# Rework of the kernel's tail: last MoE block folded into the final PSUM sums, and the last layer norm's scale and shift shared with GpSimd

A Trainium2 kernel in raw Bass, reviewed for correctness before it was run.

## The reference

~~~python
import functools
import jax, jax.numpy as jnp
from jax import lax
import numpy as np
D_MODEL = 1024
BATCH = 1
SEQ = 256
DEPTH = 1
DEC_BATCH = 8
DEC_SEQ = 1
PAST_LEN = 1024
PAGE_SIZE = 128
N_HEADS = 16
N_KV_HEADS = 2
HEAD_DIM = 64
GROUP = N_HEADS // N_KV_HEADS
WINDOW = 128
ATTN_W = N_HEADS * HEAD_DIM
KV_W = N_KV_HEADS * HEAD_DIM
D_RNN = 1280
N_RNN_BLOCKS = 10
RNN_BLOCK = D_RNN // N_RNN_BLOCKS
CONV_W = 4
LRU_C = 8.0
N_EXPERTS = 32
TOP_K = 4
D_FF = 1024
SWIGLU_LIMIT = 7.0
SWIGLU_ALPHA = 1.702
MOE_BLOCK = 128
LN_EPS = 1e-5
DEEPNORM_ALPHA = (2 * DEPTH) ** 0.25
DEEPNORM_BETA = (8 * DEPTH) ** -0.25
PROJ_SPLITS = [ATTN_W, KV_W, KV_W, D_RNN, D_RNN, D_MODEL, D_MODEL]
PROJ_W = sum(PROJ_SPLITS)
kernel_name = "hybrid_swa_rglru_moe_deepnorm_step"
def layer_norm(x, g, b):
    xf = x.astype(jnp.float32)
    mu = jnp.mean(xf, axis=-1, keepdims=True)
    var = jnp.mean(jnp.square(xf - mu), axis=-1, keepdims=True)
    return ((xf - mu) * lax.rsqrt(var + LN_EPS) * g + b).astype(x.dtype)
def alibi_slopes():
    h = jnp.arange(1, N_HEADS + 1, dtype=jnp.float32)
    return (2.0 ** (-8.0 * h / N_HEADS)).reshape(N_KV_HEADS, GROUP)
def window_attention(q, k, v, q_pos, k_pos, sinks):
    scale = HEAD_DIM ** -0.5
    scores = jnp.einsum('bnqhgd,bnshd->bnhgqs', q, k,
                        preferred_element_type=jnp.float32) * scale
    dist = (q_pos[:, :, None] - k_pos[:, None, :])
    valid = (dist >= 0) & (dist < WINDOW) & (k_pos[:, None, :] >= 0)
    slopes = alibi_slopes()[None, None, :, :, None, None]
    logits = scores - slopes * dist.astype(jnp.float32)[None, :, None, None]
    logits = jnp.where(valid[None, :, None, None], logits, -jnp.inf)
    sink = sinks.astype(jnp.float32).reshape(N_KV_HEADS, GROUP)[None, None, :, :, None, None]
    m = jnp.maximum(jnp.max(logits, axis=-1, keepdims=True), sink)
    p = jnp.exp(logits - m)
    denom = jnp.sum(p, axis=-1, keepdims=True) + jnp.exp(sink - m)
    probs = (p / denom).astype(v.dtype)
    return jnp.einsum('bnhgqs,bnshd->bnqhgd', probs, v)
def prompt_attend(q, k, v, sinks, cache_len):
    B, S = q.shape[:2]
    nb = S // WINDOW
    qb = q.reshape(B, nb, WINDOW, N_KV_HEADS, GROUP, HEAD_DIM)
    def band(t):
        tb = t.reshape(B, nb, WINDOW, N_KV_HEADS, HEAD_DIM)
        prev = jnp.pad(tb[:, :-1], ((0, 0), (1, 0), (0, 0), (0, 0), (0, 0)))
        return jnp.concatenate([prev, tb], axis=2)
    pos = jnp.arange(S, dtype=jnp.int32).reshape(nb, WINDOW)
    kpos = jnp.concatenate([pos - WINDOW, pos], axis=1)
    o = window_attention(qb, band(k), band(v), pos, kpos, sinks)
    return o.reshape(B, S, ATTN_W), k[:, S - cache_len:], v[:, S - cache_len:]
def sample_attend(q, k, v, sinks, ck, cv):
    B, T = q.shape[:2]
    cw = ck.shape[1]
    keys = jnp.concatenate([ck.astype(k.dtype), k], axis=1)
    vals = jnp.concatenate([cv.astype(v.dtype), v], axis=1)
    qpos = PAST_LEN + jnp.arange(T, dtype=jnp.int32)
    kpos = PAST_LEN - cw + jnp.arange(cw + T, dtype=jnp.int32)
    o = window_attention(q.reshape(B, 1, T, N_KV_HEADS, GROUP, HEAD_DIM),
                         keys[:, None], vals[:, None], qpos[None], kpos[None], sinks)
    return o.reshape(B, T, ATTN_W), keys[:, -cw:], vals[:, -cw:]
def rglru_branch(xr, conv_buf, h0, conv_w, conv_b, wa, ba, wx, bx, lam):
    B, T, _ = xr.shape
    xp = jnp.concatenate([conv_buf.astype(xr.dtype), xr], axis=1)
    xc = conv_b + xp[:, 0:T] * conv_w[0]
    for j in range(1, CONV_W):
        xc = xc + xp[:, j:j + T] * conv_w[j]
    new_buf = xp[:, T:]
    xcb = xc.reshape(B, T, N_RNN_BLOCKS, RNN_BLOCK)
    r = jax.nn.sigmoid(jnp.einsum('btnc,ncd->btnd', xcb, wa).reshape(B, T, D_RNN) + ba)
    i = jax.nn.sigmoid(jnp.einsum('btnc,ncd->btnd', xcb, wx).reshape(B, T, D_RNN) + bx)
    log_a = (-LRU_C * jax.nn.softplus(-lam.astype(jnp.float32))) * r.astype(jnp.float32)
    a = jnp.exp(log_a)
    b = jnp.sqrt(-jnp.expm1(2.0 * log_a)) * (i * xc).astype(jnp.float32)
    def step(h, ab):
        a_t, b_t = ab
        h = a_t * h + b_t
        return h, h
    h_last, hs = lax.scan(step, h0.astype(jnp.float32), (a.swapaxes(0, 1), b.swapaxes(0, 1)))
    return hs.swapaxes(0, 1).astype(xr.dtype), new_buf, h_last
def temporal_block(x, p, attend, conv_buf, h0):
    B, T, _ = x.shape
    proj = x @ p['w_in']
    offs = list(np.cumsum(PROJ_SPLITS)[:-1])
    q, k, v, xr, yr, ga, gb = jnp.split(proj, offs, axis=-1)
    q = q.reshape(B, T, N_HEADS, HEAD_DIM)
    k = k.reshape(B, T, N_KV_HEADS, HEAD_DIM)
    v = v.reshape(B, T, N_KV_HEADS, HEAD_DIM)
    o_attn, nk, nv = attend(q, k, v, p['attn_sinks'])
    y_rnn, new_buf, h_last = rglru_branch(xr, conv_buf, h0, p['conv_w'], p['conv_b'],
                                          p['rg_wa'], p['rg_ba'], p['rg_wx'], p['rg_bx'],
                                          p['rg_lambda'])
    y_rnn = y_rnn * jax.nn.gelu(yr)
    merged = (jax.nn.sigmoid(ga) * (o_attn @ p['w_attn_out'])
              + jax.nn.sigmoid(gb) * (y_rnn @ p['w_rnn_out']))
    return merged @ p['w_out'], nk, nv, new_buf, h_last
def moe(x, w_router, b_router, w_up, b_up, w_down, b_down):
    B, T, D = x.shape
    xt = x.reshape(-1, D)
    n_tok = xt.shape[0]
    logits = (xt @ w_router + b_router).astype(jnp.float32)
    top_v, top_i = lax.top_k(logits, TOP_K)
    gate = jax.nn.softmax(top_v, axis=-1)
    n = n_tok * TOP_K
    flat_e = top_i.reshape(-1).astype(jnp.int32)
    flat_tok = jnp.arange(n, dtype=jnp.int32) // TOP_K
    flat_g = gate.reshape(-1)
    order = jnp.argsort(flat_e)
    se = flat_e[order]
    counts = jnp.zeros((N_EXPERTS,), jnp.int32).at[flat_e].add(1)
    padded = (counts + MOE_BLOCK - 1) // MOE_BLOCK * MOE_BLOCK
    pad_end = jnp.cumsum(padded)
    pad_start = pad_end - padded
    start = jnp.cumsum(counts) - counts
    dest = pad_start[se] + jnp.arange(n, dtype=jnp.int32) - start[se]
    nb = -(-(n + N_EXPERTS * (MOE_BLOCK - 1)) // MOE_BLOCK)
    rows = nb * MOE_BLOCK
    row_tok = jnp.full((rows,), n_tok, jnp.int32).at[dest].set(flat_tok[order])
    row_g = jnp.zeros((rows,), jnp.float32).at[dest].set(flat_g[order])
    block_e = jnp.minimum(
        jnp.searchsorted(pad_end, jnp.arange(nb, dtype=jnp.int32) * MOE_BLOCK, side='right'),
        N_EXPERTS - 1).astype(jnp.int32)
    x_pad = jnp.concatenate([xt, jnp.zeros((1, D), xt.dtype)], axis=0)
    xb = x_pad[row_tok].reshape(nb, MOE_BLOCK, D)
    def expert_block(args):
        xblk, e = args
        h = xblk @ w_up[e] + b_up[e]
        glu, lin = h[:, :D_FF], h[:, D_FF:]
        glu = jnp.minimum(glu, SWIGLU_LIMIT)
        lin = jnp.clip(lin, -SWIGLU_LIMIT, SWIGLU_LIMIT)
        act = glu * jax.nn.sigmoid(SWIGLU_ALPHA * glu) * (lin + 1.0)
        return act @ w_down[e] + b_down[e]
    yb = lax.map(expert_block, (xb, block_e)).reshape(rows, D)
    y = jnp.zeros((n_tok + 1, D), jnp.float32).at[row_tok].add(
        yb.astype(jnp.float32) * row_g[:, None])[:n_tok]
    return y.astype(x.dtype).reshape(B, T, D)
def setup_inputs(seed: int = 0) -> dict:
    key = jax.random.key(seed)
    ks = jax.random.split(key, 28)
    f32 = jnp.float32
    def nrm(k, shape, s):
        return jax.random.normal(k, shape, f32) * s
    cw = min(WINDOW, PAST_LEN)
    beta = DEEPNORM_BETA
    col_scale = jnp.concatenate([
        jnp.ones((ATTN_W + KV_W,), f32), jnp.full((KV_W,), beta, f32),
        jnp.ones((2 * D_RNN + 2 * D_MODEL,), f32)])
    u = jax.random.uniform(ks[14], (DEPTH, D_RNN), f32, 0.9, 0.999)
    s = u ** (1.0 / LRU_C)
    return {
        "x_prompt": nrm(ks[0], (BATCH, SEQ, D_MODEL), 1.0),
        "x_sample": nrm(ks[1], (DEC_BATCH, DEC_SEQ, D_MODEL), 1.0),
        "cache_k": nrm(ks[2], (DEPTH, DEC_BATCH, cw, N_KV_HEADS, HEAD_DIM), 1.0),
        "cache_v": nrm(ks[3], (DEPTH, DEC_BATCH, cw, N_KV_HEADS, HEAD_DIM), beta),
        "state_conv": nrm(ks[4], (DEPTH, DEC_BATCH, CONV_W - 1, D_RNN), 1.0),
        "state_h": nrm(ks[5], (DEPTH, DEC_BATCH, D_RNN), 0.5),
        "w_in": nrm(ks[6], (DEPTH, D_MODEL, PROJ_W), D_MODEL ** -0.5) * col_scale,
        "attn_sinks": nrm(ks[7], (DEPTH, N_HEADS), 0.5),
        "conv_w": nrm(ks[8], (DEPTH, CONV_W, D_RNN), CONV_W ** -0.5),
        "conv_b": nrm(ks[9], (DEPTH, D_RNN), 0.02),
        "rg_wa": nrm(ks[10], (DEPTH, N_RNN_BLOCKS, RNN_BLOCK, RNN_BLOCK), RNN_BLOCK ** -0.5),
        "rg_ba": nrm(ks[11], (DEPTH, D_RNN), 0.02),
        "rg_wx": nrm(ks[12], (DEPTH, N_RNN_BLOCKS, RNN_BLOCK, RNN_BLOCK), RNN_BLOCK ** -0.5),
        "rg_bx": nrm(ks[13], (DEPTH, D_RNN), 0.02),
        "rg_lambda": jnp.log(s) - jnp.log1p(-s),
        "w_attn_out": nrm(ks[15], (DEPTH, ATTN_W, D_MODEL), beta * ATTN_W ** -0.5),
        "w_rnn_out": nrm(ks[16], (DEPTH, D_RNN, D_MODEL), beta * D_RNN ** -0.5),
        "w_out": nrm(ks[17], (DEPTH, D_MODEL, D_MODEL), beta * D_MODEL ** -0.5),
        "ln1_g": 1.0 + nrm(ks[18], (DEPTH, D_MODEL), 0.02),
        "ln1_b": nrm(ks[19], (DEPTH, D_MODEL), 0.02),
        "w_router": nrm(ks[20], (DEPTH, D_MODEL, N_EXPERTS), D_MODEL ** -0.5),
        "b_router": nrm(ks[21], (DEPTH, N_EXPERTS), 0.01),
        "w_up": nrm(ks[22], (DEPTH, N_EXPERTS, D_MODEL, 2 * D_FF), beta * D_MODEL ** -0.5),
        "b_up": nrm(ks[23], (DEPTH, N_EXPERTS, 2 * D_FF), 0.02),
        "w_down": nrm(ks[24], (DEPTH, N_EXPERTS, D_FF, D_MODEL), beta * D_FF ** -0.5),
        "b_down": nrm(ks[25], (DEPTH, N_EXPERTS, D_MODEL), 0.02),
        "ln2_g": 1.0 + nrm(ks[26], (DEPTH, D_MODEL), 0.02),
        "ln2_b": nrm(ks[27], (DEPTH, D_MODEL), 0.02),
    }
def reference(x_prompt, x_sample, cache_k, cache_v, state_conv, state_h,
              w_in, attn_sinks, conv_w, conv_b, rg_wa, rg_ba, rg_wx, rg_bx, rg_lambda,
              w_attn_out, w_rnn_out, w_out, ln1_g, ln1_b,
              w_router, b_router, w_up, b_up, w_down, b_down, ln2_g, ln2_b):
    cw = cache_k.shape[2]
    xp, xs = x_prompt, x_sample
    Bp, Bs = xp.shape[0], xs.shape[0]
    nk_p, nv_p, nc_p, nh_p = [], [], [], []
    nk_s, nv_s, nc_s, nh_s = [], [], [], []
    for l in range(DEPTH):
        p = {
            'w_in': w_in[l], 'attn_sinks': attn_sinks[l], 'conv_w': conv_w[l], 'conv_b': conv_b[l],
            'rg_wa': rg_wa[l], 'rg_ba': rg_ba[l], 'rg_wx': rg_wx[l], 'rg_bx': rg_bx[l],
            'rg_lambda': rg_lambda[l], 'w_attn_out': w_attn_out[l], 'w_rnn_out': w_rnn_out[l],
            'w_out': w_out[l],
        }
        moe_l = functools.partial(moe, w_router=w_router[l], b_router=b_router[l], w_up=w_up[l],
                                  b_up=b_up[l], w_down=w_down[l], b_down=b_down[l])
        mix_p, k_p, v_p, c_p, h_p = temporal_block(
            xp, p, functools.partial(prompt_attend, cache_len=cw),
            jnp.zeros((Bp, CONV_W - 1, D_RNN), xp.dtype), jnp.zeros((Bp, D_RNN), jnp.float32))
        xp = layer_norm(DEEPNORM_ALPHA * xp + mix_p, ln1_g[l], ln1_b[l])
        xp = layer_norm(DEEPNORM_ALPHA * xp + moe_l(xp), ln2_g[l], ln2_b[l])
        mix_s, k_s, v_s, c_s, h_s = temporal_block(
            xs, p, functools.partial(sample_attend, ck=cache_k[l], cv=cache_v[l]),
            state_conv[l], state_h[l])
        xs = layer_norm(DEEPNORM_ALPHA * xs + mix_s, ln1_g[l], ln1_b[l])
        xs = layer_norm(DEEPNORM_ALPHA * xs + moe_l(xs), ln2_g[l], ln2_b[l])
        nk_p.append(k_p); nv_p.append(v_p); nc_p.append(c_p); nh_p.append(h_p)
        nk_s.append(k_s); nv_s.append(v_s); nc_s.append(c_s); nh_s.append(h_s)
    return (xp, xs,
            jnp.stack(nk_p), jnp.stack(nv_p), jnp.stack(nc_p), jnp.stack(nh_p),
            jnp.stack(nk_s), jnp.stack(nv_s), jnp.stack(nc_s), jnp.stack(nh_s))
_drawn_inputs = setup_inputs
def setup_inputs(seed=0):
    import zlib
    import numpy as np
    out = dict(_drawn_inputs(seed))
    spreads = {}
    factors = {'attn_sinks': 27.454,
     'rg_ba': 8.0,
     'rg_bx': 7.831,
     'b_router': 22.554,
     'b_up': 8.0,
     'b_down': 6.308,
     'ln2_g': 7.78,
     'ln2_b': 8.695}
    for name, (base, spread) in spreads.items():
        noise = np.random.default_rng([zlib.crc32(name.encode()), seed]).standard_normal(out[name].shape)
        drawn = base * np.exp(spread * noise) if base else spread * noise
        out[name] = __import__('jax').numpy.asarray(drawn.astype(out[name].dtype))
    for name, factor in factors.items():
        out[name] = (out[name] * factor).astype(out[name].dtype)
    return out
~~~

## The kernel before

This version passed the check below.

Parts that the change does not touch are left out, as marked.

~~~python
from contextlib import ExitStack
import numpy as np
import concourse.bass as bass
from concourse import mybir
F32 = mybir.dt.float32
F32R = mybir.dt.float32r
I32 = mybir.dt.int32
ALU = mybir.AluOpType
ACT = mybir.ActivationFunctionType
AX = mybir.AxisListType
P = 128
D = 1024
SEQ, DECB = 256, 8
T = SEQ + DECB
KD = D // P
TILES = [(0, 128), (128, 128), (256, 8)]
NH, NKV, HD = 16, 2, 64
GROUP = NH // NKV
WIN = 128
KVW = NKV * HD
DR = 1280
RT = DR // P
CONV = 4
NE, TOPK, DFF = 32, 4, 1024
FT = 2 * DFF // P
LIMIT, SALPHA = 7.0, 1.702
ALPHA = 2.0 ** 0.25
EPS = 1e-5
PROJ = D + 2 * KVW + 2 * DR + 2 * D
CAP = 64
N_OUT = 11
CHAIN = 16
MAXOVER = 16
NB = NE + MAXOVER
NCOL = NB + 2
BIG = 4096.0
INVALID = 1e30
RING = 6
SLOT = 2048
SPLITS = 4
UPC = 8
NG = 4
ON_POOL = (2, 6, 10)
ON_DVE = tuple(i for i in range(12) if i not in ON_POOL)
C_ID, C_STACK, C_TRI, C_IOTA, C_DIST = 0, 128, 192, 320, 448
C_TDIST = C_DIST + 512
C_SLOPE = C_TDIST + 128
C_OV = C_SLOPE + 1
C_EIDX = C_OV + MAXOVER
C_W = C_EIDX + 1
# ... lines 51 to 108 left out
def build(nc, a):
    chunks, tiles, order, NPC = plan()
    NCH = len(chunks)
    CH_AO, CH_RO, CH_OUT, CH_LN, CH_BUP = NPC, NPC + 4, NPC + 12, NPC + 16, NPC + 17
    NT1 = len(tiles)
    N_GATES = max(n for n in range(NT1) if tiles[n][0] == "i") + 1
# ... lines 115 to 117 left out
    with ExitStack() as whole:
        def sb(name, shape, dt=F32, scope=whole):
            return scope.enter_context(nc.sbuf_tensor(name, shape, dt))
        def sem(name):
            return whole.enter_context(nc.semaphore(name))
        bank = [whole.enter_context(nc.psum_tensor(f"bank{i}", [P, 512], F32)) for i in range(8)]
# ... lines 124 to 308 left out
        gated_turned = sem("gated_turned")
        gt_ready = sem("gt_ready")
        xh_ready = sem("xh_ready")
        xl_ready = sem("xl_ready")
        xg_ready = sem("xg_ready")
        split_free = sem("split_free")
        hi_ready = sem("hi_ready")
        lo_ready = sem("lo_ready")
        lo_pool_ready = sem("lo_pool_ready")
        up_taken = sem("up_taken")
        hT_done = sem("hT_done")
        hT_taken = sem("hT_taken")
        glu_ready = sem("glu_ready")
        lin_ready = sem("lin_ready")
        sig_ready = sem("sig_ready")
        at_ready = sem("at_ready")
        y_ready = sem("y_ready")
        combined = sem("combined")
        added = sem("added")
        y_cleared = sem("y_cleared")
        final_done = sem("final_done")
        var2_ready = sem("var2_ready")
        sd2_ready = sem("sd2_ready")
        biases_loaded = sem("biases_loaded")
        fin_ready = sem("fin_ready")
        def slot(c):
            return raw[:, c % RING, :]
        def loads(c):
            return sum(2 if chunks[x][0] == "ln1" else 1 for x in range(c % RING, min(c + 1, NCH), RING)) \
                + sum(2 if (x - NCH) % 12 < UPC else 1 for x in range(NCH, c + 1) if x % RING == c % RING)
        def chunk_ready(e, c):
            e.wait_ge(loaded[c % RING], 16 * loads(c))
        def low_ready(e, i, b):
            if i in ON_POOL:
                e.wait_ge(lo_pool_ready, b * len(ON_POOL) + (ON_POOL.index(i) + 1))
            else:
                e.wait_ge(lo_ready, b * len(ON_DVE) + (ON_DVE.index(i) + 1))
        TURN_TO = (0, 1, 6, 7, 0)
        LOGITS = (5, 4, 1)
        CBANK = (6, 7)
        LOADED0 = [16 * loads(NCH + i) for i in range(12)]
        PER_BLOCK = [16 * (loads(NCH + i + 12) - loads(NCH + i)) for i in range(12)]
        block = whole.enter_context(nc.Block())
        @block.sync
        def _(sp):
            win = flat("w_in").rearrange("(k p) n -> p k n", p=P)
            wao = flat("w_attn_out").rearrange("(k p) n -> p k n", p=P)
            wro = flat("w_rnn_out").rearrange("(k p) n -> p k n", p=P)
            wout = flat("w_out").rearrange("(k p) n -> p k n", p=P)
            w_up = a["w_up"].rearrange("l e d (h j n) -> (l e d) h j n", h=2, j=NG)
            w_down = a["w_down"].rearrange("l e d n -> (l e d) n")
            def used(c):
                if c < NPC:
                    sp.wait_ge(tile_done, max(n for n in range(NT1) if tiles[n][2] == c) + 1)
                elif c < CH_RO:
                    sp.wait_ge(out_done, 2 * (c - CH_AO) + 2)
                elif c < CH_OUT:
                    sp.wait_ge(out_done, 8 + c - CH_RO + 1)
                elif c < CH_LN:
                    sp.wait_ge(mix_done, 3)
                elif c == CH_LN:
                    sp.wait_ge(x1_ready, 3)
                else:
                    sp.wait_ge(table_done, 2)
            sp.dma_start(const[:, :], a["consts"]).then_inc(s_const, 16)
            for t in range(2):
                sp.dma_start(xtok[:, t, :], a["x_prompt"][0, t * P:(t + 1) * P, :]).then_inc(s_x, 16)
            sp.dma_start(xtok[0:DECB, 2, :], a["x_sample"][:, 0, :]).then_inc(s_x, 16)
            for c, (kind, at0) in enumerate(chunks):
                if c >= RING:
# ... lines 379 to 390 left out
                elif kind == "ln1":
                    pieces = [(slot(c)[:, 0:D], a["ln1_g"].partition_broadcast(P)),
                              (slot(c)[:, D:2 * D], a["ln1_b"].partition_broadcast(P))]
                else:
                    pieces = [(slot(c)[0:NE, :], flat("b_up"))]
                for dst, src in pieces:
                    sp.dma_start(dst, src).then_inc(loaded[c % RING], 16)
            def moe_chunk(i, row0):
                c = NCH + i
                if i < UPC:
                    j, half = i // 2, i % 2
                    for h in range(2):
                        src = w_up[bass.ds(row0 + half * 512, 512), h, j, :].rearrange("(k p) n -> p k n", p=P)
                        dst = slot(c).rearrange("p (k h n) -> p k h n", k=4, h=2)[:, :, h, :]
                        sp.dma_start(dst, src).then_inc(loaded[c % RING], 16)
                    return
                src = w_down[bass.ds(row0 + (i - UPC) * 256, 256), :].rearrange("(k p) n -> p k n", p=P)
                dst = slot(c).rearrange("p (k n) -> p k n", k=2)
                sp.dma_start(dst, src).then_inc(loaded[c % RING], 16)
            for i in range(12):
                if i < RING:
                    used(NCH + i - RING)
                else:
                    low_ready(sp, i - RING, 0)
                moe_chunk(i, 0)
            sp.wait_ge(table_ready, 1)
            blocks = sp.value_load(tablei[0:1, NB:NB + 1], min_val=NE, max_val=NB)
            with sp.Fori(1, blocks) as b:
                e = sp.value_load(tablei[0:1, bass.ds(b, 1)], min_val=0, max_val=NE - 1)
                row0 = e * D
                before = b - 1
                for i in range(12):
                    if i < RING:
                        low_ready(sp, 12 + i - RING, before)
                    else:
                        low_ready(sp, i - RING, b)
                    moe_chunk(i, row0)
            sp.wait_ge(split_free, blocks * 12 + (SPLITS + UPC - 12))
            sp.dma_start(ln2[:, 0:D], a["ln2_g"].partition_broadcast(P)).then_inc(loaded[NCH % RING], 16)
            sp.dma_start(ln2[:, D:2 * D], a["ln2_b"].partition_broadcast(P)).then_inc(loaded[NCH % RING], 16)
            sp.dma_start(bdown, flat("b_down")).then_inc(biases_loaded, 16)
            for t, (t0, n) in enumerate(TILES):
                sp.wait_ge(fin_ready, t + 1)
                dst = a["o_yp"][0, t0:t0 + n, :] if t < 2 else a["o_ys"][:, 0, :]
                sp.dma_start(dst, xtok[0:n, t, :]).then_inc(y_out, 16)
            sp.wait_ge(y_out, 48)
        @block.gpsimd
        def _(pool):
            pool.dma_start(a["o_ks"][0, :, 0:WIN - 1], a["cache_k"][0, :, 1:WIN]).then_inc(s_out, 16)
            pool.dma_start(a["o_vs"][0, :, 0:WIN - 1], a["cache_v"][0, :, 1:WIN]).then_inc(s_out, 16)
            pool.dma_start(a["o_cs"][0, :, 0:2], a["state_conv"][0, :, 1:3]).then_inc(s_out, 16)
            pool.wait_ge(kv_ready, 3)
            pool.wait_ge(s_cache, 32)
            pool.dma_start(kc[P - 1:P, :, :], kv8[:, 0:1, :]).then_inc(s_new, 16)
            pool.dma_start(vc[P - 1:P, :, :], kv8[:, 1:2, :]).then_inc(s_new, 16)
            kvo = lambda name: a[name][0, :, WIN - 1, :, :].rearrange("b g d -> b (g d)")
            pool.dma_start(kvo("o_ks"), kv8[:, 0, :]).then_inc(s_out, 16)
            pool.dma_start(kvo("o_vs"), kv8[:, 1, :]).then_inc(s_out, 16)
            pool.dma_start(a["o_kp"][0, 0].rearrange("s g d -> s (g d)"), ktok[:, :]).then_inc(s_out, 16)
            pool.dma_start(a["o_vp"][0, 0].rearrange("s g d -> s (g d)"), vtok[:, 1, :]).then_inc(s_out, 16)
            pool.wait_ge(rows_ready, 3)
            pool.dma_start(a["o_cp"][0, 0], rows[0:3, :]).then_inc(s_out, 16)
            pool.dma_start(a["o_hp"][0], rows[3:4, :]).then_inc(s_out, 16)
            pool.dma_start(a["o_cs"][0, :, 2, :], rows[4:12, :]).then_inc(s_out, 16)
            pool.dma_start(a["o_hs"][0], rows[12:20, :]).then_inc(s_out, 16)
            pool.wait_ge(s_out, 16 * N_OUT)
            pool.wait_ge(table_ready, 1)
            blocks = pool.value_load(tablei[0:1, NB:NB + 1], min_val=NE, max_val=NB)
            with pool.Fori(0, blocks) as b:
                for i in ON_POOL:
                    pool.wait_ge(hi_ready, b * 12 + (i + 1))
                    pool.tensor_tensor(lo[:, i % SPLITS, :], slot(NCH + i), hi[:, i % SPLITS, :].bitcast(F32),
                                       ALU.subtract).then_inc(lo_pool_ready, 1)
        @block.scalar
        def _(act):
            r0 = 0
            for name in ("conv_w", "conv_b", "rg_ba", "rg_bx", "rg_lambda"):
                src = a[name][0].rearrange("j (t p) -> (j t) p", p=P) if name == "conv_w" \
                    else a[name][0].rearrange("(t p) -> t p", p=P)
                n = 40 if name == "conv_w" else RT
                act.dma_start(parr[r0:r0 + n, :], src).then_inc(s_par, 16)
                r0 += n
            act.dma_start(statr[0:24, :], a["state_conv"][0].rearrange("b j c -> (b j) c")).then_inc(s_par, 16)
            act.dma_start(statr[24:32, :], a["state_h"][0]).then_inc(s_par, 16)
            act.dma_start(sink[:, :], a["attn_sinks"].partition_broadcast(P)).then_inc(s_misc, 16)
            act.dma_start(sinkc[:, :], a["attn_sinks"].rearrange("l h -> h l")).then_inc(s_misc, 16)
            act.dma_start(kc[0:P - 1, :, :], a["cache_k"][0, :, 1:WIN].rearrange("b w g d -> w b (g d)"))\
                .then_inc(s_cache, 16)
            act.dma_start(vc[0:P - 1, :, :], a["cache_v"][0, :, 1:WIN].rearrange("b w g d -> w b (g d)"))\
                .then_inc(s_cache, 16)
            act.dma_start(wr[:, :, :], flat("w_router").rearrange("(k p) e -> p k e", p=P)).then_inc(s_bd, 16)
            act.dma_start(brb[:, :], a["b_router"].partition_broadcast(P)).then_inc(s_bd, 16)
            def turned_x(g, frm, ready, done):
                act.wait_ge(ready, g + 1)
                if g < 4:
                    t, d0 = g // 2, 4 * (g % 2)
                    act.activation(xT[:, d0:d0 + 4, t * P:(t + 1) * P],
                                   bank[frm][:, :].rearrange("p (d n) -> p d n", d=4), ACT.Copy).then_inc(done, 1)
                else:
                    act.activation(xT[:, :, SEQ:T], bank[frm][:, 0:64].rearrange("p (d n) -> p d n", d=KD),
                                   ACT.Copy).then_inc(done, 1)
            for g in range(5):
                turned_x(g, g, x_turned, xT_ready)
# ... lines 494 to 499 left out
            for what, n in order:
                if what == "tile":
# ... lines 502 to 504 left out
                    if name == "kv":
                        ins = act.activation((kT if idx == 0 else vT)[:, :], ps, ACT.Copy)
                    elif name == "q":
                        ins = act.activation(qT[:, idx, :], ps, ACT.Copy, scale=HD ** -0.5)
# ... lines 509 to 517 left out
                    else:
                        ins = act.activation({"yr": yr, "ga": ga, "gb": gb}[name][:, idx, :], ps, ACT.Copy)
                    ins.then_inc(tile_evac, 1)
                elif what == "kvturn":
                    act.wait_ge(lam_in, 1)
# ... lines 523 to 592 left out
            for g, (c0, w) in enumerate(((0, 512), (512, 512), (1024, 256))):
                act.wait_ge(pack_turned, g + 1)
                act.activation(rows[:, c0:c0 + w], bank[5 + g][0:20, 0:w], ACT.Copy).then_inc(rows_ready, 1)
            def root(t, ready, done):
                n = TILES[t][1]
                act.wait_ge(ready, t + 1)
                act.activation(sd[0:n, t:t + 1], mv[0:n, t, 1:2], ACT.Sqrt, bias=epsc[0:n, :]).then_inc(done, 1)
            def exponentials(t):
                n = TILES[t][1]
# ... lines 602 to 604 left out
            for t, (_, n) in enumerate(TILES):
                root(t, var_ready, sd_ready)
                for g in ((0, 1), (2, 3), (4,))[t]:
                    turned_x(g, TURN_TO[g], x1_turned, x1T_ready)
                act.activation(xh[0:n, t, :], xtok[0:n, t, :], ACT.Copy).then_inc(xh_ready, 1)
                if t == 1:
                    exponentials(0)
# ... lines 612 to 622 left out
            def take_gather(count):
                act.wait_ge(gathered, count)
                for h in range(2):
                    ins = act.activation(gx[:, h * 512:(h + 1) * 512], bank[6 + h][:, :], ACT.Copy)
                ins.then_inc(gx_ready, 1)
            def take_turned(count):
                act.wait_ge(gx_turned, count)
                for h in range(2):
                    ins = act.activation(xg[:, 4 * h:4 * h + 4, :],
                                         bank[6 + h][:, :].rearrange("p (d n) -> p d n", d=4), ACT.Copy)
                ins.then_inc(xg_ready, 1)
            def take_gt(count):
                act.wait_ge(gated_turned, count)
                act.activation(gt[:, :], bank[7][:, 0:T], ACT.Copy).then_inc(gt_ready, 1)
            def take_y(before):
                act.wait_ge(split_free, before * 12 + SPLITS)
                for j in range(2):
                    act.activation(ysb[:, j * 512:(j + 1) * 512], bank[4 + j][:, :], ACT.Copy).then_inc(y_ready, 1)
            take_gather(1)
            take_turned(1)
# ... lines 643 to 681 left out
        def _(pe):
            pe.wait_ge(s_const, 16)
            pe.wait_ge(s_x, 48)
            def turn_x(g, to, done):
                if g < 4:
                    t, d0 = g // 2, 4 * (g % 2)
# ... lines 688 to 690 left out
                else:
                    for d in range(KD):
                        last = pe.transpose(bank[to][:, d * 8:d * 8 + 8], xtok[0:DECB, 2, d * P:(d + 1) * P],
                                            ident[0:DECB, 0:DECB])
                last.then_inc(done, 1)
            for g in range(5):
                turn_x(g, g, x_turned)
# ... lines 698 to 718 left out
            def weigh(h):
# ... lines 720 to 726 left out
                pe.matmul(o[:, HD:P], pT[:, h % 2, P:2 * P], vv(0), start=True, stop=False)
                pe.matmul(o[:, HD:P], pT[:, h % 2, 2 * P:3 * P], vv(1), start=False, stop=True).then_inc(pv_done, 1)
            seen = set()
            for what, n in order:
                if what == "tile":
# ... lines 732 to 737 left out
                    if name in ("r", "i"):
                        pe.wait_ge(conv_ready, idx + 1 if name == "r" else RT)
                        last = pe.matmul(bank[n % 4][:, 0:T], slot(c)[:, idx * P:(idx + 1) * P], xc[:, idx, :],
                                         start=True, stop=True)
# ... lines 742 to 747 left out
                elif what == "parturn":
                    pe.wait_ge(s_par, 16 * 7)
                    pe.transpose(bank[5][:, 0:80], parr[:, :], ident[0:80, 0:80]).then_inc(par_turned, 1)
                    for k in range(RT):
                        last = pe.transpose(bank[6][:, k * 32:(k + 1) * 32], statr[:, k * P:(k + 1) * P],
                                            ident[0:32, 0:32])
                    last.then_inc(par_turned, 1)
                elif what == "kvturn":
# ... lines 756 to 760 left out
                    pe.transpose(bank[7][0:DECB, 0:P], kT[:, SEQ:T], ident)
                    pe.transpose(bank[7][0:DECB, P:2 * P], vT[:, SEQ:T], ident).then_inc(kv_turned, 1)
                elif what == "step":
                    if n == 0:
# ... lines 765 to 880 left out
            pe.matmul(bank[7][0:NE, 8:9], const[0:NE, C_TRI:C_TRI + NE], ov[:, 1:2], start=True, stop=True)
            pe.matmul(bank[7][0:1, 16:17], ov[:, 1:2], ones[0:NE, 0:1], start=True, stop=True).then_inc(start_done, 1)
            pe.wait_ge(route_ready, 3)
            for t, (t0, n) in enumerate(TILES):
# ... lines 885 to 917 left out
            def turn_gates():
                for t, (t0, n) in enumerate(TILES):
                    last = pe.transpose(bank[7][:, t0:t0 + n], gated[0:n, t, :], ident[0:n, 0:n])
                last.then_inc(gated_turned, 1)
            def combine(tiles_, added_before):
                for d in tiles_:
                    if d >= 2:
                        pe.wait_ge(added, added_before + (d - 1))
                    pe.matmul(bank[CBANK[d % 2]][:, 0:T], ysb[:, d * P:(d + 1) * P], gt[:, :], start=True, stop=True)\
                        .then_inc(combined, 1)
# ... lines 928 to 936 left out
            with pe.Fori(0, blocks) as b:
# ... lines 938 to 966 left out
                def turn_up(j):
                    pe.wait_ge(up_taken, b * NG + (j + 1))
                    pe.wait_ge(hT_taken, b * NG + (j + 1))
                    for f in range(4):
                        last = pe.transpose(bank[2 + j % 2][:, f * P:(f + 1) * P], hsb[:, j % 2, f * P:(f + 1) * P],
                                            ident)
                    last.then_inc(hT_done, 1)
                pe.wait_ge(xg_ready, b + 1)
# ... lines 975 to 981 left out
                pe.wait_ge(y_ready, b * 2 + 2)
                combine((0, 1), b * 8)
                up(3)
                combine((2,), b * 8)
                up(4)
                turn_up(1)
                combine((3, 4), b * 8)
                up(5)
                combine((5, 6), b * 8)
                up(6)
                turn_up(2)
                combine((7,), b * 8)
                pe.wait_ge(onehot_ready, b + 2)
                pe.wait_ge(added, b * 8 + 7)
                gather(0)
                up(7)
                pe.wait_ge(added, b * 8 + 8)
                gather(1)
                turn_up(3)
                down(8)
                turn_gathered(b + 2)
                down(9)
                down(10)
                down(11)
            pe.wait_ge(gated_ready, blocks + 1)
            pe.wait_ge(xg_ready, blocks + 1)
            turn_gates()
            pe.wait_ge(gt_ready, blocks + 1)
            pe.wait_ge(y_ready, blocks * 2 + 2)
            combine(range(KD), blocks * 8)
            pe.wait_ge(biases_loaded, 16)
            pe.wait_ge(added, blocks * 8 + 8)
            for t, (t0, n) in enumerate(TILES):
                for h in range(2):
                    o = bank[2 * t + h][0:n, :]
                    pe.matmul(o, gateT[:, t0:t0 + n], bdown[:, h * 512:(h + 1) * 512], start=True, stop=False)
                    for j in range(4):
                        last = pe.matmul(o[:, j * P:(j + 1) * P], yT[:, 4 * h + j, t0:t0 + n], ident,
                                         start=False, stop=j == 3)
                last.then_inc(final_done, 1)
        @block.vector
        def _(dve):
            steps = [0]
            def link(ins):
                steps[0] += 1
                ins.then_inc(v, 1)
                dve.wait_ge(v, steps[0])
            link(dve.memset(warm[:, :], 0.0))
            link(dve.memset(epsc[:, :], EPS))
            link(dve.memset(kz[:, :, :], 0.0))
            link(dve.memset(xrp[:, :, 0:3], 0.0))
            link(dve.memset(posb[:, :, :], -1.0))
            link(dve.memset(gateb[:, :, :], 0.0))
            link(dve.memset(ones[:, :], 1.0))
            dve.wait_ge(par_turned, 2)
            dve.tensor_copy(par[:, :], bank[5][:, 0:80]).then_inc(par_ready, 1)
            dve.tensor_copy(stat[:, :, :], bank[6][:, 0:320].rearrange("p (n c) -> p n c", n=RT)).then_inc(par_ready, 1)
            dve.wait_ge(par_ready, 2)
            lam = par[:, 70:80]
            L = lambda i: lamt[:, i, :]
            link(dve.tensor_scalar(L(0), lam, -1.0, None, ALU.mult))
            dve.tensor_tensor(L(1), lam, L(0), ALU.max).then_inc(lam_in, 1)
            dve.wait_ge(lam_exp, 1)
            link(dve.tensor_scalar(L(3), L(2), 2.0, None, ALU.add))
            link(dve.reciprocal(L(3), L(3)))
            link(dve.tensor_tensor(L(3), L(2), L(3), ALU.mult))
            link(dve.tensor_tensor(L(4), L(3), L(3), ALU.mult))
            link(dve.memset(L(5), 1.0 / 19.0))
            for k in range(17, 0, -2):
                link(dve.tensor_tensor(L(5), L(5), L(4), ALU.mult))
                link(dve.tensor_scalar(L(5), L(5), 1.0 / k, None, ALU.add))
            link(dve.tensor_tensor(L(5), L(5), L(3), ALU.mult))
            link(dve.tensor_scalar(L(0), L(0), 0.0, None, ALU.max))
            link(dve.scalar_tensor_tensor(out=L(5), in0=L(5), scalar=2.0, in1=L(0), op0=ALU.mult, op1=ALU.add))
            link(dve.tensor_scalar(L(6), L(5), -8.0, None, ALU.mult))
            dve.tensor_scalar(L(7), L(5), 8.0, None, ALU.mult).then_inc(lam_ready, 1)
            dve.wait_ge(tile_evac, 2)
            for g in range(2):
# ... lines 1060 to 1074 left out
            def conv(n):
# ... lines 1076 to 1082 left out
                for j in range(1, CONV):
# ... lines 1084 to 1089 left out
                    else:
                        ins.then_inc(conv_ready, 1)
            def recurrence():
                dve.wait_ge(tanh_done, RT)
# ... lines 1094 to 1111 left out
            for what, n in order:
# ... lines 1113 to 1123 left out
                elif what == "sample" and n == 1:
# ... lines 1125 to 1135 left out
                    dve.tensor_tensor(slog, slog, srow[:, 0, :].unsqueeze(2).broadcast_to([NH, DECB, P]),
                                      ALU.subtract).then_inc(s_sm, 1)
                    dve.wait_ge(s_ex, 2)
                    link(dve.tensor_reduce(srow[:, 2, :], slog, AX.X, ALU.add))
# ... lines 1140 to 1166 left out
            dve.wait_ge(gates_done, 4)
            for m in range(16):
                dve.wait_ge(out_done, m + 1)
                ps = bank[m % 4][:, 0:T]
                if m < 8:
                    dve.tensor_tensor(ga[:, m, :], ga[:, m, :], ps, ALU.mult).then_inc(out_evac, 1)
                else:
                    f = m - 8
                    dve.tensor_tensor(gb[:, f, :], gb[:, f, :], ps, ALU.mult).then_inc(out_evac, 1)
                    dve.wait_ge(out_evac, m + 1)
                    dve.tensor_tensor(ga[:, f, :], ga[:, f, :], gb[:, f, :], ALU.add).then_inc(merged_ready, 1)
            def moments(t, psums, var_sem):
                n = TILES[t][1]
                for h in range(2):
                    x = xtok[0:n, t, h * 512:(h + 1) * 512]
                    link(dve.scalar_tensor_tensor(out=x, in0=x, scalar=ALPHA, in1=psums[h][0:n, :],
                                                  op0=ALU.mult, op1=ALU.add))
                    link(dve.bn_stats(stats[0:n, t, h * 6:h * 6 + 6], x))
                dve.bn_aggr(mv[0:n, t, :], stats[0:n, t, :]).then_inc(var_sem, 1)
            def normalise(t, sd_sem, g_row, b_row, done):
                n = TILES[t][1]
                x = xtok[0:n, t, :]
                dve.wait_ge(sd_sem, t + 1)
                link(dve.reciprocal(rstd[0:n, t:t + 1], sd[0:n, t:t + 1]))
                link(dve.tensor_scalar(x, x, mv[0:n, t, 0:1], rstd[0:n, t:t + 1], ALU.subtract, ALU.mult))
                link(dve.tensor_tensor(x, x, g_row[0:n, :], ALU.mult))
                dve.tensor_tensor(x, x, b_row[0:n, :], ALU.add).then_inc(done, 1)
            R = lambda i, t, n: rt[0:n, i, t, :]
            def select(t):
                n = TILES[t][1]
                dve.wait_ge(logits_done, t + 1)
                l = lgt[0:n, t, :]
                v4 = m8[0:n, t, TOPK - 1:TOPK]
                link(dve.tensor_tensor(l, bank[LOGITS[t]][0:n, 0:NE], brb[0:n, :], ALU.add))
                link(dve.max(m8[0:n, t, :], l))
                dve.tensor_scalar(rsm[0:n, 0, t:t + 1], m8[0:n, t, 0:1], -1.0, None, ALU.mult).then_inc(top_ready, 1)
                dve.tensor_scalar(R(1, t, n), l, v4, None, ALU.is_equal)
                link(dve.tensor_scalar(R(0, t, n), l, v4, None, ALU.is_gt))
                link(dve.tensor_reduce(rsm[0:n, 1, t:t + 1], R(0, t, n), AX.X, ALU.add))
                link(dve.tensor_scalar(rsm[0:n, 1, t:t + 1], rsm[0:n, 1, t:t + 1], -1.0, float(TOPK),
                                       ALU.mult, ALU.add))
                link(dve.tensor_tensor_scan(R(2, t, n), ones[0:n, 0:NE], R(1, t, n), 0.0, ALU.mult, ALU.add))
                link(dve.scalar_tensor_tensor(out=R(3, t, n), in0=R(2, t, n), scalar=rsm[0:n, 1, t:t + 1],
                                              in1=R(1, t, n), op0=ALU.is_le, op1=ALU.mult))
                dve.tensor_tensor(R(4, t, n), R(0, t, n), R(3, t, n), ALU.add).then_inc(mask_ready, 1)
            def softmax(t):
                n = TILES[t][1]
                dve.wait_ge(mask_ready, t + 1)
                dve.wait_ge(exp_ready, t + 1)
                link(dve.tensor_tensor(R(5, t, n), R(5, t, n), R(4, t, n), ALU.mult))
                link(dve.tensor_reduce(rsm[0:n, 2, t:t + 1], R(5, t, n), AX.X, ALU.add))
                link(dve.reciprocal(rsm[0:n, 3, t:t + 1], rsm[0:n, 2, t:t + 1]))
                link(dve.tensor_scalar(R(7, t, n), R(5, t, n), rsm[0:n, 3, t:t + 1], None, ALU.mult))
            def low_tokens(t):
                n = TILES[t][1]
                dve.wait_ge(xh_ready, t + 1)
                dve.tensor_tensor(xl[0:n, t, :], xtok[0:n, t, :], xh[0:n, t, :].bitcast(F32), ALU.subtract)\
                    .then_inc(xl_ready, 1)
            chunk_ready(dve, CH_LN)
            dve.wait_ge(s_bd, 32)
            mixed = [(bank[4], bank[5]), (bank[6], bank[7]), (bank[2], bank[3])]
            for t in range(3):
                dve.wait_ge(mix_done, t + 1)
                moments(t, mixed[t], var_ready)
                normalise(t, sd_ready, slot(CH_LN)[:, 0:D], slot(CH_LN)[:, D:2 * D], x1_ready)
                if t == 1:
                    select(0)
# ... lines 1234 to 1245 left out
            for j in range(2, 5):
# ... lines 1247 to 1251 left out
                else:
                    ins.then_inc(over_ready, 1)
            for t, (_, n) in enumerate(TILES):
                link(dve.scalar_tensor_tensor(out=R(6, t, n), in0=bank[6][0:n, t * NE:(t + 1) * NE], scalar=BIG,
                                              in1=R(4, t, n), op0=ALU.add, op1=ALU.mult))
                dve.tensor_scalar(R(6, t, n), R(6, t, n), BIG, None, ALU.subtract).then_inc(route_ready, 1)
            dve.wait_ge(start_done, 1)
            dve.wait_ge(over_ready, 1)
# ... lines 1260 to 1272 left out
            dve.tensor_copy(posmT[:, :], bank[0][0:NE, 0:T])
            dve.tensor_copy(gateT[:, :], bank[1][0:NE, 0:T]).then_inc(routeT_ready, 1)
            low_tokens(2)
            for y in range(2):
# ... lines 1277 to 1283 left out
            dve.wait_ge(s_out, 16 * N_OUT)
            def one_hot(col, done):
                for t, (_, n) in enumerate(TILES):
                    ins = dve.tensor_scalar(onehot[0:n, t, CAP:2 * CAP], iota[0:n, 0:CAP], posb[0:n, col, t], None, ALU.is_equal)
                ins.then_inc(done, 1)
            def gates(col, done):
                for t, (_, n) in enumerate(TILES):
                    ins = dve.tensor_scalar(gated[0:n, t, :], iota[0:n, :], posb[0:n, col, t], gateb[0:n, col, t],
                                            ALU.is_equal, ALU.mult)
                ins.then_inc(done, 1)
            def add(d, count):
                dve.wait_ge(combined, count)
                dve.tensor_tensor(yT[:, d, :], yT[:, d, :], bank[CBANK[d % 2]][:, 0:T], ALU.add)\
                    .then_inc(added, 1)
            one_hot(bass.ds(1, 1), onehot_ready)
            gates(bass.ds(0, 1), gated_ready)
# ... lines 1300 to 1309 left out
            def split(i, b):
                dve.wait_ge(hi_ready, b * 12 + (i + 1))
                dve.tensor_tensor(lo[:, i % SPLITS, :], slot(NCH + i), hi[:, i % SPLITS, :].bitcast(F32),
                                  ALU.subtract).then_inc(lo_ready, 1)
            split(0, 0)
            with dve.Fori(0, blocks) as b:
                inner = [0]
                def chain(ins):
                    inner[0] += 1
                    ins.then_inc(vm, 1)
                    dve.wait_ge(vm, b * CHAIN + inner[0])
                def clamp(j):
# ... lines 1322 to 1327 left out
                    dve.wait_ge(hT_taken, b * NG + (j + 3))
                    dve.tensor_scalar(o[:, 0:2, :], o[:, 0:2, :], LIMIT, None, ALU.min).then_inc(glu_ready, 1)
                    dve.tensor_scalar(o[:, 2:4, :], o[:, 2:4, :], LIMIT + 1, None, ALU.min).then_inc(lin_ready, 1)
                def activate(j):
                    dve.wait_ge(sig_ready, b * NG + (j + 1))
# ... lines 1333 to 1338 left out
                    chain(dve.tensor_copy(high, o))
                    dve.tensor_tensor(low, o, high.bitcast(F32), ALU.subtract).then_inc(at_ready, 1)
                def adds(*tiles_):
                    for d in tiles_:
# ... lines 1343 to 1347 left out
                clamp(0)
                adds(0, 1)
                dve.wait_ge(gathered, b + 1)
                one_hot(bass.ds(b + 2, 1), onehot_ready)
                adds(2)
                split(7, b)
                activate(0)
                clamp(1)
                adds(3, 4)
                split(8, b)
                adds(5)
                activate(1)
                adds(6)
                split(9, b)
                clamp(2)
                adds(7)
                activate(2)
                clamp(3)
                split(11, b)
                activate(3)
                split(0, b + 1)
                dve.wait_ge(gated_turned, b + 2)
                gates(bass.ds(b + 1, 1), gated_ready)
                assert inner[0] == CHAIN
            for d in range(KD):
                add(d, blocks * 8 + (d + 1))
            dve.wait_ge(loaded[NCH % RING], blocks * PER_BLOCK[0] + LOADED0[0])
            for t in range(3):
                dve.wait_ge(final_done, t + 1)
                moments(t, (bank[2 * t], bank[2 * t + 1]), var2_ready)
                normalise(t, sd2_ready, ln2[:, 0:D], ln2[:, D:2 * D], fin_ready)
INS = ["x_prompt", "x_sample", "cache_k", "cache_v", "state_conv", "state_h", "w_in", "attn_sinks", "conv_w", "conv_b",
       "rg_wa", "rg_ba", "rg_wx", "rg_bx", "rg_lambda", "w_attn_out", "w_rnn_out", "w_out", "ln1_g", "ln1_b",
       "w_router", "b_router", "w_up", "b_up", "w_down", "b_down", "ln2_g", "ln2_b"]
OUTS = [("o_yp", (1, SEQ, D)), ("o_ys", (DECB, 1, D)), ("o_kp", (1, 1, WIN, NKV, HD)), ("o_vp", (1, 1, WIN, NKV, HD)),
        ("o_cp", (1, 1, CONV - 1, DR)), ("o_hp", (1, 1, DR)), ("o_ks", (1, DECB, WIN, NKV, HD)),
        ("o_vs", (1, DECB, WIN, NKV, HD)), ("o_cs", (1, DECB, CONV - 1, DR)), ("o_hs", (1, DECB, DR))]
def kernel(**inputs):
    import concourse.bacc as bacc
    from concourse.bass_utils import run_bass_kernel_spmd
    nc = bacc.Bacc("TRN2", target_bir_lowering=False, num_devices=1)
    arrays, aps = {}, {}
    for name in INS + ["consts"]:
        x = constants() if name == "consts" else np.ascontiguousarray(inputs[name])
        arrays["in_" + name] = x
        aps[name] = nc.dram_tensor("in_" + name, x.shape, mybir.dt.from_np(x.dtype), kind="ExternalInput").ap()
    for name, shape in OUTS:
        aps[name] = nc.dram_tensor("out_" + name, shape, F32, kind="ExternalOutput").ap()
    build(nc, aps)
    r = run_bass_kernel_spmd(nc, [arrays], core_ids=[0])
    return tuple(r.results[0]["out_" + name] for name, _ in OUTS)
~~~

## The change

The change shortens the tail after the expert loop. The last block's expert output no longer goes through `combine` and eight `add` steps into `yT`. The PE multiplies `gt` by `ysb` straight into the PSUM groups that already hold the bias and the transposed `yT`, and it starts the first group while ScalarE is still evacuating the gates and the last output. For the two prompt tiles, the final multiply by `ln2_g` and add of `ln2_b` move to GpSimd, so VectorE can start the next tile's moments sooner.

~~~diff
--- before.py
+++ after.py
@@ -329,8 +329,11 @@
         final_done = sem("final_done")
         var2_ready = sem("var2_ready")
         sd2_ready = sem("sd2_ready")
         biases_loaded = sem("biases_loaded")
+        normal_ready = sem("normal_ready")
+        scaled = sem("scaled")
+        fin_pool_ready = sem("fin_pool_ready")
         fin_ready = sem("fin_ready")
         def slot(c):
             return raw[:, c % RING, :]
         def loads(c):
@@ -429,9 +432,12 @@
             sp.dma_start(ln2[:, 0:D], a["ln2_g"].partition_broadcast(P)).then_inc(loaded[NCH % RING], 16)
             sp.dma_start(ln2[:, D:2 * D], a["ln2_b"].partition_broadcast(P)).then_inc(loaded[NCH % RING], 16)
             sp.dma_start(bdown, flat("b_down")).then_inc(biases_loaded, 16)
             for t, (t0, n) in enumerate(TILES):
-                sp.wait_ge(fin_ready, t + 1)
+                if t < 2:
+                    sp.wait_ge(fin_pool_ready, t + 1)
+                else:
+                    sp.wait_ge(fin_ready, 1)
                 dst = a["o_yp"][0, t0:t0 + n, :] if t < 2 else a["o_ys"][:, 0, :]
                 sp.dma_start(dst, xtok[0:n, t, :]).then_inc(y_out, 16)
             sp.wait_ge(y_out, 48)
         @block.gpsimd
@@ -460,8 +466,13 @@
                 for i in ON_POOL:
                     pool.wait_ge(hi_ready, b * 12 + (i + 1))
                     pool.tensor_tensor(lo[:, i % SPLITS, :], slot(NCH + i), hi[:, i % SPLITS, :].bitcast(F32),
                                        ALU.subtract).then_inc(lo_pool_ready, 1)
+            for t in range(2):
+                pool.wait_ge(normal_ready, t + 1)
+                pool.tensor_tensor(xtok[:, t, :], xtok[:, t, :], ln2[:, 0:D], ALU.mult).then_inc(scaled, 1)
+                pool.wait_ge(scaled, t + 1)
+                pool.tensor_tensor(xtok[:, t, :], xtok[:, t, :], ln2[:, D:2 * D], ALU.add).then_inc(fin_pool_ready, 1)
         @block.scalar
         def _(act):
             r0 = 0
             for name in ("conv_w", "conv_b", "rg_ba", "rg_bx", "rg_lambda"):
@@ -1005,21 +1016,33 @@
                 down(11)
             pe.wait_ge(gated_ready, blocks + 1)
             pe.wait_ge(xg_ready, blocks + 1)
             turn_gates()
+            pe.wait_ge(biases_loaded, 16)
+            pe.wait_ge(added, blocks * 8)
+            def final(t, h):
+                return bank[2 * t + h][0:TILES[t][1], :]
+            def sums(t):
+                t0, n = TILES[t]
+                for h in range(2):
+                    pe.matmul(final(t, h), gateT[:, t0:t0 + n], bdown[:, h * 512:(h + 1) * 512], start=True, stop=False)
+                    for j in range(4):
+                        pe.matmul(final(t, h)[:, j * P:(j + 1) * P], yT[:, 4 * h + j, t0:t0 + n], ident,
+                                  start=False, stop=False)
+            def last_block(t):
+                t0, n = TILES[t]
+                for h in range(2):
+                    last = pe.matmul(final(t, h), gt[:, t0:t0 + n], ysb[:, h * 512:(h + 1) * 512],
+                                     start=False, stop=True)
+                last.then_inc(final_done, 1)
+            sums(0)
             pe.wait_ge(gt_ready, blocks + 1)
             pe.wait_ge(y_ready, blocks * 2 + 2)
-            combine(range(KD), blocks * 8)
-            pe.wait_ge(biases_loaded, 16)
-            pe.wait_ge(added, blocks * 8 + 8)
-            for t, (t0, n) in enumerate(TILES):
-                for h in range(2):
-                    o = bank[2 * t + h][0:n, :]
-                    pe.matmul(o, gateT[:, t0:t0 + n], bdown[:, h * 512:(h + 1) * 512], start=True, stop=False)
-                    for j in range(4):
-                        last = pe.matmul(o[:, j * P:(j + 1) * P], yT[:, 4 * h + j, t0:t0 + n], ident,
-                                         start=False, stop=j == 3)
-                last.then_inc(final_done, 1)
+            last_block(0)
+            sums(1)
+            last_block(1)
+            sums(2)
+            last_block(2)
         @block.vector
         def _(dve):
             steps = [0]
             def link(ins):
@@ -1187,9 +1210,13 @@
                 n = TILES[t][1]
                 x = xtok[0:n, t, :]
                 dve.wait_ge(sd_sem, t + 1)
                 link(dve.reciprocal(rstd[0:n, t:t + 1], sd[0:n, t:t + 1]))
-                link(dve.tensor_scalar(x, x, mv[0:n, t, 0:1], rstd[0:n, t:t + 1], ALU.subtract, ALU.mult))
+                ins = dve.tensor_scalar(x, x, mv[0:n, t, 0:1], rstd[0:n, t:t + 1], ALU.subtract, ALU.mult)
+                if g_row is None:
+                    ins.then_inc(done, 1)
+                    return
+                link(ins)
                 link(dve.tensor_tensor(x, x, g_row[0:n, :], ALU.mult))
                 dve.tensor_tensor(x, x, b_row[0:n, :], ALU.add).then_inc(done, 1)
             R = lambda i, t, n: rt[0:n, i, t, :]
             def select(t):
@@ -1368,15 +1395,16 @@
                 split(0, b + 1)
                 dve.wait_ge(gated_turned, b + 2)
                 gates(bass.ds(b + 1, 1), gated_ready)
                 assert inner[0] == CHAIN
-            for d in range(KD):
-                add(d, blocks * 8 + (d + 1))
             dve.wait_ge(loaded[NCH % RING], blocks * PER_BLOCK[0] + LOADED0[0])
             for t in range(3):
                 dve.wait_ge(final_done, t + 1)
                 moments(t, (bank[2 * t], bank[2 * t + 1]), var2_ready)
-                normalise(t, sd2_ready, ln2[:, 0:D], ln2[:, D:2 * D], fin_ready)
+                if t < 2:
+                    normalise(t, sd2_ready, None, None, normal_ready)
+                else:
+                    normalise(t, sd2_ready, ln2[:, 0:D], ln2[:, D:2 * D], fin_ready)
 INS = ["x_prompt", "x_sample", "cache_k", "cache_v", "state_conv", "state_h", "w_in", "attn_sinks", "conv_w", "conv_b",
        "rg_wa", "rg_ba", "rg_wx", "rg_bx", "rg_lambda", "w_attn_out", "w_rnn_out", "w_out", "ln1_g", "ln1_b",
        "w_router", "b_router", "w_up", "b_up", "w_down", "b_down", "ln2_g", "ln2_b"]
 OUTS = [("o_yp", (1, SEQ, D)), ("o_ys", (DECB, 1, D)), ("o_kp", (1, 1, WIN, NKV, HD)), ("o_vp", (1, 1, WIN, NKV, HD)),
~~~

## The check

The check is the build for the chip, then a run in the instruction-level simulator with its race detector on. The run must end, and the outputs must be finite and agree with the reference within bounds. The ways it can end:

A. it passes
B. a data race: two accesses to the same memory (SBUF, PSUM or DRAM) that nothing orders, a PSUM bank conflict among them
C. a semaphore race: a wait that different increments can meet, or an increment or clear that is not ordered with a wait and can change what the wait sees
D. deadlock or hang: instructions wait on each other for ever, whether the build finds the cycle, the simulator stops, or the run times out
E. NaN or inf turns up in an output or on the way
F. wrong values: finite, but they differ from the reference by more than the check allows
G. a read of memory that was never written or still holds another tile's data, or an access out of bounds
H. the build refuses the kernel: no space, an operand or instruction that the hardware rules do not allow, or a check of the builder such as low-precision accumulation
I. the chip stops the program with an error

## The review, before the run

**PSUM banks 0 and 1, the riskiest place.** `sums(0)` now writes them before the `y_ready` wait and without the old `pe.wait_ge(added, blocks * 8 + 8)`. By the layout of the visible code these banks held the up projection: `turn_up` writes 2 and 3, `take_y` reads 4 and 5, and gather and combine use 6 and 7. The last reader is the evacuation counted by `up_taken`. `turn_up(3)` waits `up_taken >= b * NG + 4`, earlier in PE program order, so those reads are over. The matmuls of `up` are in omitted lines, so this bank assignment is inferred.

**Banks 2 and 3.** `sums(1)` follows the `y_ready` wait. The last readers are `clamp(2)` and `clamp(3)` on VectorE. `activate(3)` follows them and feeds `down(11)`. PE also waits `gated_ready >= blocks + 1`, which VectorE raises at the end of its last trip.

**Banks 4 and 5.** `take_y` reads them. `y_ready >= blocks * 2 + 2` covers the two initial increments plus two per block, so both final copies are done before `sums(2)`.

**Bank 7.** `turn_gates` writes it and `take_gt` reads it. Nothing writes it afterwards, since the trailing combine is gone.

**Accumulation.** Each bank gets one `start=True` matmul over all 512 columns, four 128-column matmuls, then one 512-column matmul with `stop=True`. The groups for h=0 and h=1 are open together but lie in different banks. The Trainium skill's PSUM page says a `first_mm` clears only its own bank and quadrants, so neither group loses its bits.

**Algebra.** `combine` formed `ysb.T @ gt`, with D on partitions. `last_block` forms `gt[:, t0:t0+n].T @ ysb`, which is [n, 512] with the same 128-slot contraction. The gates are column `blocks`, belonging to block `blocks - 1`, and `ysb` is that block's output. It is added once, because the eight trailing `add` calls were removed with the trailing `combine`. The operand pair is the same with roles swapped, so the dtypes still match. M=8 for the sample tile already occurs with `gateT`.

**`added`.** Each trip adds eight, so the total is `blocks * 8`. PE now waits for exactly that. No visible wait needs the eight removed increments. ScalarE's post-loop lines are hidden, and a wait there on `added` or `combined` would hang. The visible helpers `take_gt` and `take_y` wait only on `gated_turned` and `split_free`, so this is unlikely.

**`biases_loaded`.** SP issues that DMA after `split_free >= blocks * 12`, reached inside the loop. Moving PE's wait ahead of `gt_ready` makes no cycle.

**`xtok` and `ln2` on GpSimd.** VectorE raises `normal_ready` on the `tensor_scalar` that writes tile t, and the pool waits `t + 1`. VectorE waited for `loaded[NCH % RING]` at the count that includes both `ln2` DMAs before any `normal_ready` increment, so the pool's `ln2` reads are ordered through it. The multiply-to-add dependency on the pool is covered by `scaled`: increments 1 and 2, waits 1 and 2. The Trainium skill's GPSIMD page asks for such a wait only across cores; here it is present anyway. While the pool works on tile 0, VectorE touches tile 1 of `xtok`, `stats`, `mv` and `rstd`. These are disjoint.

**Output semaphores.** `fin_pool_ready` reaches 2, with waits of 1 and 2. `fin_ready` is raised once, for t=2, and SP waits for 1. `y_out` still reaches 48.

**`link` counting.** The early return in `normalise` raises only `done` and skips `link` entirely, so `steps[0]` and `v` stay equal. The first layer norm still passes rows and takes the old path.

**Build rules.** GpSimd touches SBUF only, with equal fp32 shapes starting at partition 0. Three semaphores are added; the total is partly hidden but looks below the 256 on the core, of which some are reserved.

**Numerics.** Only the order of an fp32 sum changes.

The place that deserves the least trust is the early `sums(0)` into banks 0 and 1, and it closes through `up_taken`.

Chances: A 90%, B 4%, C 1%, D 1.5%, E 0.5%, F 1.5%, G 0.5%, H 1%, I 0%.

Forecast: A

## The result

The version passed the check.

## Which parts matter

Each of these was run through the same check:

- the change without its part at lines 464 to 464 (from `@block.scalar`) of the kernel before: deadlocked ("DeadlockException: Deadlock detected! / simulate(): machine quiescent with 5 timeline(s) still parked — deadlock: /   core 0 I-3517: parked on SemWait { wait: SyncWait { sync_type: semaphore, id: 97, ant_name: Some("barrier_Pool_Activation_PE_DVE_SP_release"), wait_mode: sem_ge_imm, wait_value: Some(1), wait_reg: None }, receive_overhead_ns: 4 }")
- the change without its part at lines 1009 to 1021 (from `pe.wait_ge(gt_ready, blocks + 1)`) of the kernel before: deadlocked ("DeadlockException: Deadlock detected! / simulate(): machine quiescent with 28 timeline(s) still parked — deadlock: /   core 0 I-2508: parked on DeviceAcquire { device: Engine { engine: PE, component: WAIT_STAGE }, role: OTHER, parts: DeviceParts { mask: 65535, mode: 0 } }")

## Why

The result is a pass, and two runs with a part left out show two places where edits depend on each other.

**`added`.** The old PE tail ran `combine(range(KD), blocks * 8)`, and VectorE answered each `combined` with an `add`. The change removes both sides. `added` now ends at `blocks * 8`, eight per trip.

The second run keeps the old PE tail (lines 1009 to 1021) without the eight trailing adds, and it deadlocks. In code order, VectorE leaves its loop and goes to `dve.wait_ge(final_done, t + 1)` with no `add` before it. PE reaches `d = 2` in `combine` and waits at `pe.wait_ge(added, added_before + (d - 1))` for `blocks * 8 + 1`, ahead of any `final_done` increment. So PE waits for VectorE, and VectorE for PE. The tool names one parked instruction, at the PE wait stage. That it queues behind this wait is read from the counts.

**The output semaphores.** SP now waits for `fin_pool_ready` on the prompt tiles. The first run leaves out the GpSimd lines that raise it, and it deadlocks. In code order, SP's `sp.wait_ge(fin_pool_ready, t + 1)` stands before its DMA and before the end of the block, and no line is left that raises that semaphore. The printed timeline, waiting on the barrier release, fits engines held at the end of the block by SP. For the sample tile `fin_ready` is raised once and SP waits for 1. A leftover `t + 1` would ask for 3 and hang (not run).

**`xtok` and `ln2`.** `normal_ready` sits on the `tensor_scalar` that writes tile t, and GpSimd waits for `t + 1`. The multiply raises `scaled`, the add waits for it and raises `fin_pool_ready`, and only then does SP store the tile. VectorE's `loaded[NCH % RING]` wait comes before its first `normal_ready`, so GpSimd's `ln2` reads also follow the loads. Putting `fin_pool_ready` on the multiply would let SP read a tile still being written (not run).

**PSUM.** PE's own waits order the reuse:
- Banks 0 and 1 are safe through the `up_taken` wait in `turn_up(3)`, if `up` writes there and `up_taken` counts the reads of those banks; those lines are left out.
- Banks 2 and 3 hold the turned up projection. `clamp(3)` waits for `hT_taken` at `b * NG + 6`, and the last `gated_ready` comes after it.
- Banks 4 and 5 are read by `take_y`. PE's wait `y_ready >= blocks * 2 + 2` stands before `sums(2)`.

Moving `sums(2)` above both the `gt_ready` and the `y_ready` waits could set a PE write against ScalarE's copy (not run).

**`yT` and the algebra.** `pe.wait_ge(added, blocks * 8)` repeats a threshold that PE met in the last trip: `pe.wait_ge(added, b * 8 + 8)` with `b = blocks - 1`. The new matmul adds `gt.T @ ysb` to a sum whose first matmul has `start=True` over all 512 columns. That bank has no other starting matmul before `stop=True`. Keeping the old `combine`, its eight adds and the wait for `blocks * 8 + 8` ahead of `sums(0)` as well would have counted the last block twice (not run).

**Not settled.** No run removes the `scaled` wait, the early `sums(0)` or the `biases_loaded` move by itself, so the need for each is not shown. ScalarE's lines after the loop are left out.

## On a chip

No run on a chip is shown. The Trainium skill's PSUM page says two engines on one bank and quadrant at the same time raise a collision error on the chip, and different engines' accesses to a bank are kept apart here by semaphores, so the pass rests on the simulator and its race detector agreeing with the hardware on those orders. Any time won is also unmeasured.

## The review in hindsight

The review was right. A step that a run backs is the count of `added`: "the total is `blocks * 8`. PE now waits for exactly that. No visible wait needs the eight removed increments." The run that keeps the old PE tail deadlocks, which agrees with that count. That SP's waits need the increments of `fin_pool_ready` is likewise backed by the run without the GpSimd lines; no run tests the count of `fin_ready` by itself.

It has one real flaw. "The last readers are `clamp(2)` and `clamp(3)` on VectorE" is stated as fact, although the lines of `clamp` that would show a bank being read are left out. The printed `hT_taken` wait inside `clamp` was the firmer ground: whichever engine raises it, VectorE passes that wait before it raises the final `gated_ready`. The review marked the similar inference for banks 0 and 1 as inferred, and not this one.

It also did not notice that the new `added` wait repeats one already passed in the last trip of PE's loop.

## What to carry to other kernels

When a change removes the increments of a semaphore, list every wait on it and compute the new final count; the run that kept a `combine` needing `blocks * 8 + 1` deadlocked. When a step moves to another engine, check that the moved code raises the semaphore its consumer now waits for; without the GpSimd lines the kernel deadlocked too. When matmuls start earlier, find for each PSUM bank the wait on PE that proves its last reader has finished, since two engines in one bank and quadrant at the same time are an error on the chip.
